# A change to a kernel

A Trainium2 kernel in raw Bass for eight cores. Each change is traced through the code before it is run; then its result is given, and at the end why.

## The inputs

From the reference program:

~~~python
D_MODEL = 1024
BATCH = 4
SEQ = 4096
DEPTH = 1
DEC_BATCH = 32
DEC_SEQ = 8
PAST_LEN = 8192
PAGE_SIZE = 128
N_DA_HEADS = 4
DA_DK = 64
DA_DV = 128
DA_WIDTH = N_DA_HEADS * DA_DV
QK_WIDTH = N_DA_HEADS * 2 * DA_DK
N_SG_GROUPS = 4
SG_CH = (D_MODEL - DA_WIDTH) // N_SG_GROUPS
SG_WIDTH = N_SG_GROUPS * SG_CH
CHUNK = 128
IN_WIDTH = 2 * QK_WIDTH + DA_WIDTH + 2 * SG_WIDTH
MIX_WIDTH = DA_WIDTH + SG_WIDTH
N_BUCKETS = 32
MAX_DISTANCE = 128
Q_BLOCK = 128
N_EXPERT_GROUPS = 4
EXPERTS_PER_GROUP = 4
N_EXPERTS = N_EXPERT_GROUPS * EXPERTS_PER_GROUP
TOP_K_IN_GROUP = 2
D_EXPERT = 512
N_MOD = 6
EPS = 1e-6
def setup_inputs(seed: int = 0) -> dict:
    key = jax.random.key(seed)
    ks = jax.random.split(key, 32)
    n_pages = PAST_LEN // PAGE_SIZE
    n_pool = (DEC_BATCH * n_pages * 5) // 4
    f32 = jnp.float32
    def nrm(k, shape, s):
        return jax.random.normal(k, shape, f32) * s
    page_table = jax.random.permutation(ks[6], n_pool)[:DEC_BATCH * n_pages]
    page_table = page_table.reshape(DEC_BATCH, n_pages).astype(jnp.int32)
    return {
        'x_prompt': nrm(ks[0], (BATCH, SEQ, D_MODEL), 1.0),
        'x_sample': nrm(ks[1], (DEC_BATCH, DEC_SEQ, D_MODEL), 1.0),
        'c_prompt': nrm(ks[2], (BATCH, D_MODEL), 1.0),
        'c_sample': nrm(ks[3], (DEC_BATCH, D_MODEL), 1.0),
        'cache_k': nrm(ks[4], (n_pool, DEPTH, PAGE_SIZE, N_DA_HEADS, 2 * DA_DK), 1.0),
        'cache_v': nrm(ks[5], (n_pool, DEPTH, PAGE_SIZE, N_DA_HEADS, DA_DV), 1.0),
        'page_table': page_table,
        'w_ada': nrm(ks[7], (DEPTH, D_MODEL, N_MOD * D_MODEL), 0.5 * D_MODEL ** -0.5),
        'b_ada': nrm(ks[8], (DEPTH, N_MOD * D_MODEL), 0.01),
        'w_in': nrm(ks[9], (DEPTH, D_MODEL, IN_WIDTH), D_MODEL ** -0.5),
        'w_o': nrm(ks[10], (DEPTH, MIX_WIDTH, D_MODEL), MIX_WIDTH ** -0.5),
        'lam_q1': nrm(ks[11], (DEPTH, DA_DK), 0.1),
        'lam_k1': nrm(ks[12], (DEPTH, DA_DK), 0.1),
        'lam_q2': nrm(ks[13], (DEPTH, DA_DK), 0.1),
        'lam_k2': nrm(ks[14], (DEPTH, DA_DK), 0.1),
        'g_subln': 1.0 + nrm(ks[15], (DEPTH, DA_DV), 0.02),
        'rel_bias': nrm(ks[16], (N_BUCKETS, N_DA_HEADS), 0.5),
        'g_sg_ln': 1.0 + nrm(ks[17], (DEPTH, N_SG_GROUPS, SG_CH), 0.02),
        'b_sg_ln': nrm(ks[18], (DEPTH, N_SG_GROUPS, SG_CH), 0.02),
        'w_s': nrm(ks[19], (DEPTH, N_SG_GROUPS, CHUNK, CHUNK), CHUNK ** -0.5),
        'b_s': 1.0 + nrm(ks[20], (DEPTH, N_SG_GROUPS, CHUNK), 0.1),
        'w_rg': nrm(ks[21], (DEPTH, D_MODEL, N_EXPERT_GROUPS), D_MODEL ** -0.5),
        'b_rg': nrm(ks[22], (DEPTH, N_EXPERT_GROUPS), 0.01),
        'w_re': nrm(ks[23], (DEPTH, D_MODEL, N_EXPERTS), D_MODEL ** -0.5),
        'b_re': nrm(ks[24], (DEPTH, N_EXPERTS), 0.01),
        'w_gate': nrm(ks[25], (DEPTH, N_EXPERTS, D_MODEL, D_EXPERT), D_MODEL ** -0.5),
        'w_up': nrm(ks[26], (DEPTH, N_EXPERTS, D_MODEL, D_EXPERT), D_MODEL ** -0.5),
        'w_down': nrm(ks[27], (DEPTH, N_EXPERTS, D_EXPERT, D_MODEL), D_EXPERT ** -0.5),
        'g_final': 1.0 + nrm(ks[28], (D_MODEL,), 0.02),
    }
~~~

## The kernel

This version passes the check below. Parts that the changes do not touch are left out, as marked.

~~~python
import numpy as np
import concourse.bass as bass
import concourse.mybir as mybir
F32 = mybir.dt.float32
BF16 = mybir.dt.bfloat16
I32 = mybir.dt.int32
AF = mybir.ActivationFunctionType
ALU = mybir.AluOpType
AX = mybir.AxisListType
_ESZ = {}
def _esz(dt):
    s = str(dt)
# ... lines 13 to 22 left out
def box(ap):
# ... lines 24 to 27 left out
    off = ap.offset
# ... lines 29 to 59 left out
class Prog:
# ... lines 61 to 113 left out
    def mm(self, out, lhsT, rhs, start=True, stop=True, **kw):
        return self._add('pe', 'c', lambda e: e.matmul(out, lhsT, rhs, start=start, stop=stop, **kw),
                         [lhsT, rhs], [out])
    def tr(self, out, in_, ident):
        return self._add('pe', 'c', lambda e: e.transpose(out, in_, ident), [in_, ident], [out])
    def act(self, out, in_, func, bias=0.0, scale=1.0, accum_out=None):
        rd = [in_]
        if not isinstance(bias, (int, float)):
            rd.append(bias)
        if not isinstance(scale, (int, float)):
            rd.append(scale)
        kw = {}
        if accum_out is not None:
            kw['accum_out'] = accum_out
        return self._add('act', 'c', lambda e: e.activation(out, in_, func, bias=bias, scale=scale, **kw),
                         rd, [out, accum_out])
    def ts(self, eng, out, in0, s1, s2=None, op0=ALU.mult, op1=None, accum_out=None):
        rd = [in0]
        if not isinstance(s1, (int, float)):
            rd.append(s1)
        if s2 is not None and not isinstance(s2, (int, float)):
            rd.append(s2)
        kw = {}
        if op1 is not None:
            kw['op1'] = op1
        if accum_out is not None:
            kw['accum_out'] = accum_out
        return self._add(eng, 'c', lambda e: e.tensor_scalar(out, in0, s1, s2, op0, **kw), rd, [out, accum_out])
    def tt(self, eng, out, in0, in1, op):
        return self._add(eng, 'c', lambda e: e.tensor_tensor(out, in0, in1, op), [in0, in1], [out])
    def stt(self, eng, out, in0, scalar, in1, op0, op1):
        rd = [in0, in1]
        if not isinstance(scalar, (int, float)):
            rd.append(scalar)
        return self._add(eng, 'c', lambda e: e.scalar_tensor_tensor(out, in0, scalar, in1, op0, op1), rd, [out])
    def copy(self, eng, out, in_):
        if eng == 'act':
            return self._add('act', 'c', lambda e: e.copy(out, in_), [in_], [out])
        return self._add(eng, 'c', lambda e: e.tensor_copy(out, in_), [in_], [out])
    def red(self, eng, out, in_, op, axis=AX.X):
        return self._add(eng, 'c', lambda e: e.tensor_reduce(out, in_, axis, op), [in_], [out])
# ... lines 155 to 158 left out
    def dma(self, q, out, in_, extra_reads=(), **kw):
        kind = 'sw' if q == 'pool' else 'dma'
        return self._add(q, kind, lambda e: e.dma_start(out=out, in_=in_, **kw), [in_] + list(extra_reads), [out])
    def custom(self, eng, kind, fn, reads, writes):
        return self._add(eng, kind, fn, reads, writes)
    def emit(self):
# ... lines 165 to 202 left out
        for op in ops:
# ... lines 204 to 217 left out
            for key, val in need.items():
# ... lines 219 to 221 left out
                op.waits.append((key, val))
                nwaits += 1
        self.stats = dict(n_ops=len(ops), n_waits=nwaits, marked=dict(cnt), n_dma=dict(di))
# ... lines 225 to 264 left out
D = 1024
EPS = 1e-6
# ... lines 267 to 275 left out
NT = 48
TPS = 12
def build_program(do_sample=True):
    nc = bass.Bass("TRN2", target_bir_lowering=False)
    def din(name, shape, dt=F32):
        return nc.dram_tensor(name, list(shape), dt, kind="ExternalInput").ap()
    def dout(name, shape, dt=F32):
        return nc.dram_tensor(name, list(shape), dt, kind="ExternalOutput").ap()
    xp = din("xp", [4096, D])
    xs = din("xs", [32, D])
    cin = din("cin", [5, D])
    w_ada = din("w_ada", [D, 6 * D])
    b_ada = din("b_ada", [1, 6 * D])
    w_in = din("w_in", [D, 2560])
# ... lines 290 to 311 left out
    gfin_in = din("gfin", [1, D])
# ... lines 313 to 325 left out
    yp = dout("yp", [2048, D])
    ys = dout("ys", [32, D])
    kp = dout("kp", [2048, 512])
# ... lines 329 to 332 left out
    x1scr = nc.dram_tensor("x1scr", [2176, D], F32, kind="Internal").ap()
    h2scr = nc.dram_tensor("h2scr", [2080, D], BF16, kind="Internal").ap()
    modscr = nc.dram_tensor("modscr", [5, 2 * D], F32, kind="Internal").ap()
    wbscr = nc.dram_tensor("wbscr", [2048, 12288], BF16, kind="Internal").ap()
    yscr = nc.dram_tensor("yscr", [NT * 128, D], F32, kind="Internal").ap()
    P = Prog(nc)
    with contextlib.ExitStack() as st:
      if True:
            def sb(name, shape, dt):
                return st.enter_context(nc.sbuf_tensor("s_" + name, list(shape), dt))
            A1 = sb("A1", [128, 52480], BF16)
            A2 = sb("A2", [128, 20480], BF16)
# ... lines 345 to 360 left out
            xt = [sb("xt%d" % i, [128, D], F32) for i in range(2)]
            sq = sb("sq", [128, D], BF16)
            cst = sb("cst", [128, 8], F32)
            xn = [sb("xn%d" % i, [128, D], BF16) for i in range(4)]
            W3 = sb("W3", [128, 13312], BF16)
            QT = A1[:, 0:8192].rearrange("p (h t) -> p h t", h=4)
            SGT = A1[:, 8192:16384].rearrange("p (g t) -> p g t", g=4)
            KT = A1[:, 16384:32768].rearrange("p (h t) -> p h t", h=4)
            VS = A1[:, 32768:49408].rearrange("p (b h c) -> p b h c", b=32, h=4)
# ... lines 370 to 377 left out
            WST = [A1[:, i * 12288:(i + 1) * 12288] for i in range(4)]
            WIN = A2[:, 0:20480].rearrange("p (k n) -> p k n", k=8)
# ... lines 380 to 385 left out
            k16s = [W3[:, 11264 + i * 512:11264 + (i + 1) * 512] for i in range(2)]
            vlbs = [W3[:, 12288 + i * 512:12288 + (i + 1) * 512] for i in range(2)]
            sgc = TAIL[:, 0:512]
            sqv = TAIL[:, 512:1024]
            us = A1[:, 51456:51584].rearrange("p (g t) -> p g t", g=4)
            gtmp = sq[:].bitcast(F32)
            wach = [A1[:, 16384 + i * 4096:16384 + (i + 1) * 4096].rearrange("p (k n) -> p k n", k=8) for i in range(3)]
            wach += [A1[:, 41216 + i * 4096:41216 + (i + 1) * 4096].rearrange("p (k n) -> p k n", k=8) for i in range(2)]
            mrow = A1[:, 30720:31744].bitcast(F32)
            bac = A1[:, 31744:32768].bitcast(F32)
            su0 = A1[:, 0:5120].bitcast(F32)
            su1 = A1[:, 5120:6400].bitcast(F32)
            su2 = A1[:, 6400:6656].bitcast(F32)
            su3 = A1[:, 8192:10240].bitcast(F32)
# ... lines 400 to 410 stand in the diff
            xnf = [W3[:, 4096 + i * 2048:4096 + (i + 1) * 2048].bitcast(F32) for i in range(3)]
            tmpf = W3[:, 11264:13312].bitcast(F32)
            xg = [W3[:, i * 1024:(i + 1) * 1024] for i in range(3)]
            xT = [W3[:, 3072 + i * 1024:3072 + (i + 1) * 1024].rearrange("p (k t) -> p k t", k=8) for i in range(2)]
            hrow = [W3[:, 5120 + i * 512:5120 + (i + 1) * 512] for i in range(2)]
            hTt = [W3[:, 6144 + i * 512:6144 + (i + 1) * 512].rearrange("p (f t) -> p f t", f=4) for i in range(2)]
            silt = [W3[:, 7168 + i * 1024:7168 + (i + 1) * 1024].bitcast(F32) for i in range(2)]
            yst = [W3[:, 9216 + i * 2048:9216 + (i + 1) * 2048].bitcast(F32) for i in range(2)]
            pall = st.enter_context(nc.psum_tensor("pb", [128, 4096], F32))
            pb = [pall[:, i * 512:(i + 1) * 512] for i in range(8)]
            pbi = [0]
            nbanks = [8]
            def nextbank():
                b = pb[pbi[0] % nbanks[0]]
                pbi[0] += 1
                return b
# ... lines 427 to 440 left out
            def pcopy(eng, out, in_):
                if eng == 'act':
                    P.act(out, in_, AF.Copy)
                else:
                    P.copy(eng, out, in_)
# ... lines 446 to 450 left out
            cint = xt[0][0:5, :]
# ... lines 452 to 454 left out
            P.dma('sp', selsb[:], sel_in)
            P.memset('dve', onesb[:], 1.0)
            P.memset('dve', cst[:, 0:1], -0.5)
            def ada_load(n):
                wa = wach[n] if n < 3 else wach[3 + n % 2]
                P.dma('pool', wa, w_ada[:, n * 512:(n + 1) * 512].rearrange("(k p) n -> p k n", p=128))
            for n in range(4):
                ada_load(n)
            for k in range(8):
                P.dma('pool', WIN[:, k, :], w_in[k * 128:(k + 1) * 128, :])
            ada_load(4)
            scs = xt[1][0:5, :]
            P.act(scs, cint, AF.Silu)
            b0 = nextbank()
            for kc in range(8):
                P.tr(b0[:, kc * 5:(kc + 1) * 5], scs[:, kc * 128:(kc + 1) * 128], idf[0:5, 0:5])
            scT = cT[:].rearrange("p (k r) -> p k r", k=8)
            P.copy('dve', scT, b0[:, 0:40].rearrange("p (k r) -> p k r", k=8))
            def ada(n):
                wa = wach[n] if n < 3 else wach[3 + n % 2]
                P.dma('sp', bac[0:5, :], b_ada[:, n * 512:(n + 1) * 512].to_broadcast([5, 512]))
                bk = nextbank()
# ... lines 477 to 484 stand in the diff
                    for j in range(4):
                        P.tr(bk2[:, j * 5:(j + 1) * 5], mrow[0:5, j * 128:(j + 1) * 128], idf[0:5, 0:5])
                    P.ts('dve', modT[:, n * 4:(n + 1) * 4, :], bk2[:, 0:20].rearrange("p (k r) -> p k r", k=4),
                         1.0 * part, None, op0=ALU.add)
                elif part in (3, 4):
                    if part == 4:
                        P.ts('dve', mrow[0:5, :], mrow[0:5, :], 1.0, None, op0=ALU.add)
                    P.dma('sp', modscr[:, (n - 6) * 512:(n - 5) * 512], mrow[0:5, :])
                else:
                    Gp, Gs = (G1p, G1s) if part == 2 else (G2p, G2s)
                    bk3 = nextbank()
                    P.mm(bk3[:], selsb[0:5, 0:128], mrow[0:5, :])
                    P.copy('dve', Gp[:, c0:c0 + 512], bk3[:])
                    bk4 = nextbank()
                    P.mm(bk4[0:32, :], selsb[0:5, 128:160], mrow[0:5, :])
                    P.copy('dve', Gs[:, c0:c0 + 512], bk4[0:32, :])
            def xload(i):
                P.dma('sp', xt[i % 2][:], xp[i * 128:(i + 1) * 128, :])
            P.dma('sp', su0, biasg)
            P.dma('sp', su1, maskg)
            P.dma('sp', sml[:, 12:16], b31_in.to_broadcast([128, 4]))
            lamt = su4[:, 0:256]
            P.dma('sp', lamt, lam4.to_broadcast([128, 256]))
            P.dma('sp', sml[:, 8:9], gsub_in)
# ... lines 509 to 512 left out
            P.dma('sp', bsSB[:], bsS_in.to_broadcast([128, 128]))
            P.dma('sp', brB[:], br_in.to_broadcast([128, 20]))
# ... lines 515 to 517 left out
            P.dma('sp', sgc, bs_in.to_broadcast([128, 512]))
# ... lines 519 to 569 left out
            def prepass(n, after=None):
                for _ in range(n):
                    e = ppi[0]
                    if e == 64:
                        return
                    ppi[0] += 1
                    P.dma('pool', wbscr[e * 32:(e + 1) * 32, :].rearrange("p (a b) -> p a b", a=6),
                          w_exp[e * 32:(e + 1) * 32, :].rearrange("p (a b) -> p a b", a=6),
                          extra_reads=[] if after is None else [after])
            def norms(src, t0, col):
                v = nsq[:].rearrange("p (h t) -> p h t", h=4)
                P.tt('dve', v, src[:, :, t0:t0 + 128], src[:, :, t0:t0 + 128], ALU.mult)
                for h in range(4):
                    P.mm(bNorm[:, col + h:col + h + 1], v[:, h, :], onesb[:, 0:1])
            def norm_blk(g, j):
                if g < 8:
                    i = g * 4 + j
                    norm_rows(xt[i % 2][:], 128, xn[j][:], xn[j][:])
                    if i + 2 < 32:
                        xload(i + 2)
                    elif i == 30:
                        P.dma('sp', xt[0][0:32, :], xs)
                elif j == 0:
                    norm_rows(xt[0][0:32, :], 32, xn[0][0:32, :], xn[0][0:32, :])
            def turn(g, dkp):
                hT = hTs[g % 2]
                bk = nextbank()
                pT = bk[:].bitcast(BF16)
                if g < 8:
                    for d2 in range(2):
                        dk = dkp * 2 + d2
                        for j in range(4):
                            P.tr(pT[:, d2 * 512 + j * 128: d2 * 512 + (j + 1) * 128], xn[j][:, dk * 128:(dk + 1) * 128], idb[:])
                    for d2 in range(2):
                        dk = dkp * 2 + d2
                        affine('act' if d2 else 'dve', hT[:, dk, :], pT[:, d2 * 512:(d2 + 1) * 512], modT[:, 8 + dk, 0:1], modT[:, dk, 0:1])
                elif dkp == 0:
                    for dk in range(8):
                        P.tr(pT[:, dk * 32:(dk + 1) * 32], xn[0][0:32, dk * 128:(dk + 1) * 128], idb[0:32, 0:32])
                    for s in range(4):
                        o_ = hT[:, :, s * 8:(s + 1) * 8]
                        f_ = gtmp[:, s * 64:(s + 1) * 64].rearrange("p (k t) -> p k t", k=8)
                        P.tt('dve', f_, pT[:, 0:256].rearrange("p (k t) -> p k t", k=8)[:, :, s * 8:(s + 1) * 8],
                             modT[:, 8:16, 1 + s:2 + s].to_broadcast([128, 8, 8]), ALU.mult)
                        P.tt('dve', o_, f_, modT[:, 0:8, 1 + s:2 + s].to_broadcast([128, 8, 8]), ALU.add)
            sti = [0]
            def stage_out(dst, bank):
                t_ = stg[sti[0] % 3]
                sti[0] += 1
                P.act(t_, bank[:], AF.Copy)
                P.dma('sp', dst, t_)
            def rows_mm(bank, hT, c0, j):
                for dk in range(8):
                    P.mm(bank[:], hT[:, dk, j * 128:(j + 1) * 128], WIN[:, dk, c0:c0 + 512], start=(dk == 0), stop=(dk == 7))
            def cols_mm(bank, hT, c0, t0):
                for h2 in range(2):
                    for dk in range(8):
                        P.mm(bank[:, h2 * 256:(h2 + 1) * 256], WIN[:, dk, c0 + h2 * 128:c0 + (h2 + 1) * 128], hT[:, dk, t0:t0 + 256],
# ... lines 628 to 633 stand in the diff
                norm_blk(0, j)
            for dkp in range(4):
                turn(0, dkp)
            for g in range(8):
                hT = hTs[g % 2]
                t0 = 2 * g * 128
                q0 = g * 512
# ... lines 641 to 676 stand in the diff
                    bk = nextbank()
                    cols_mm(bk, hT, 1536 + hh * 256, 0)
# ... lines 679 to 685 stand in the diff
                        P.mm(bk2[:, gi * 128:(gi + 1) * 128], vlbs[j][:, gi * 128:(gi + 1) * 128], wts[:, gi, :])
                    for gi in range(4):
                        P.stt('dve', gtmp[:, gi * 128:(gi + 1) * 128], bk2[:, gi * 128:(gi + 1) * 128], gT[:, gi:gi + 1],
# ... lines 689 to 701 stand in the diff
            P.dma('sp', gsgB, gsg_in.to_broadcast([32, 512]))
            P.dma('sp', bsgB, bsg_in.to_broadcast([32, 512]))
            P.memset('dve', VS[:, :, :, 128:129], 1.0)
            SK = sb("SK", [128, 4, 32], BF16)
            SVs = [xn[1 + s_ // 2][0:8, (s_ % 2) * 512:(s_ % 2 + 1) * 512] for s_ in range(4)]
            SQ = sb("SQ", [128, 4, 32], BF16)
            SGS = sb("SGS", [128, 4, 32], BF16)
            bk = nextbank()
            for dk in range(8):
                P.mm(bk[0:32, :], hT[:, dk, 0:32], WIN[:, dk, 512:1024], start=(dk == 0), stop=(dk == 7))
            P.act(stg[0][0:32, :], bk[0:32, :], AF.Copy)
# ... lines 713 to 715 left out
            pKT = bk2[:].bitcast(BF16)
# ... lines 717 to 778 left out
            def s_stage(j):
# ... lines 780 to 783 left out
                for pos in range(2):
                    pblk = _pblk(u, pos)
                    for m in range(2):
                        P.mm(ps_[:, m * 2 + pos, col0:256], KT[m * 64:(m + 1) * 64, h, pblk * 128:(pblk + 1) * 128],
                             QT[m * 64:(m + 1) * 64, h, c * 256 + col0:(c + 1) * 256])
                P.act(pt_[:, :, col0:256], ps_[:, :, col0:256], AF.Exp, bias=negC, scale=0.125)
            def bias_stage(j):
                c, h, u, sp_list = units[j]
                pt_ = PT[j % 4]
                for (pos, a, idx) in sp_list:
# ... lines 794 to 819 stand in the diff
                r = max(u - 2 * c, 0)
                pt_ = PT[j % 4]
                for qb in range(r, 2):
                    acc = pb[4 + qb]
                    for pos in range(2):
                        pblk = _pblk(u, pos)
                        for m in range(2):
                            P.mm(acc[:, m * 129:(m + 1) * 129], pt_[:, m * 2 + pos, qb * 128:(qb + 1) * 128],
# ... lines 828 to 834 stand in the diff
            def sample_steps():
                S_all = A2[:, 0:8192].bitcast(F32).rearrange("p (t c) -> p t c", c=64)
                gt_f = [A2[:, 8192 + i * 4096:8192 + (i + 1) * 4096].bitcast(F32) for i in range(3)]
                KTp = [A1[:, 49408 + i * 1024:49408 + (i + 1) * 1024].rearrange("p (x t) -> p x t", x=8) for i in range(2)]
                SBT = xn[0][:, 0:512].bitcast(F32).rearrange("p (r c) -> p r c", r=4)
                SBN = xn[0][:, 512:768].bitcast(F32)
                dsl = xn[0][:, 768:896].bitcast(F32)
                Dm = xn[0][:, 896:960].bitcast(F32)
                oc = xn[3][:, 512:768].bitcast(F32)
                QB = xn[3][:, 0:256].rearrange("p (s h c) -> p s h c", s=4, h=4)
                blkm = SMB[0:32, :]
                tmp = [xt[0][:, i * 512:(i + 1) * 512] for i in range(2)]
# ... lines 847 to 875 left out
                def gather(n):
                    if n >= len(groups):
                        return
                    table, col = groups[n]
                    dst = gt_f[n % 3]
                    off = bass.IndirectOffsetOnAxis(ap=idx[:, col:col + 1], axis=0)
                    P.custom('pool', 'sw',
                             lambda e: e.indirect_dma_start(out=dst, out_offset=None, in_=table, in_offset=off),
                             [idx[:, col:col + 1]], [dst])
# ... lines 885 to 894 left out
                for s_ in range(4):
# ... lines 896 to 934 left out
                    def probs(ch):
                        Sc = S_all[:, ch * 8:(ch + 1) * 8, :]
                        t_ = tmp[ch % 2].rearrange("p (t c) -> p t c", c=64)
# ... lines 938 to 940 left out
                    P.tt('dve', oq[0:8, :], Snew[0:8, :], MB[0:8, :], ALU.subtract)
                    P.act(Pn[0:8, :], oq[0:8, :], AF.Exp)
                    yield 0.3
                    for t in range(0, 64, 2):
# ... lines 945 to 948 left out
                        for tt_ in (t, t + 1):
                            o = (tt_ // 8) * 1024 + (tt_ % 8) * 64
                            pv = A2[:, o:o + 64]
                            P.mm(bS[0:64, :], pv, gt_b[gn % 2][:, tt_ % 4, :], start=(tt_ == 0), stop=False)
# ... lines 953 to 959 stand in the diff
                    On = tmp[0][0:64, :]
                    P.ts('dve', On, bS[0:64, :], sm2[0:64, 2:3], None, op0=ALU.mult)
                    yield 0.5
                    P.mm(bK[0:32, :], Dm[0:64, :], On)
                    ob = tmp[1][0:32, :]
                    P.tt('dve', ob, bK[0:32, :], blkm, ALU.mult)
                    P.red('dve', oc[0:32, :], ob.rearrange("p (h d) -> p d h", h=4), ALU.add)
                    P.tt('dve', osb[0:32, :], oc[0:32, :], oc[0:32, :], ALU.mult)
                    P.red('dve', sm2[0:32, 3:4], osb[0:32, :], ALU.add)
                    P.ts('dve', sm2[0:32, 4:5], sm2[0:32, 3:4], 1.0 / 128, EPS, op0=ALU.mult, op1=ALU.add)
                    P.tt('pool', sm2[0:32, 5:6], sm2[0:32, 4:5], cst[0:32, 0:1], ALU.pow)
                    yield 0.5
# ... lines 972 to 984 left out
            def b2_load(p):
                if p < 17:
                    t = seq[p]
                    if t < 16:
                        prow = _pblk(t, 0) * 128
# ... lines 990 to 996 stand in the diff
                if j < len(units):
                    usum += uw[j]
                while done < STEPS_TOTAL * usum / sum(uw):
# ... lines 1000 to 1003 left out
                if j < len(units):
                    s_stage(j)
                if 1 <= j <= len(units):
# ... lines 1007 to 1013 stand in the diff
                        P.dma('pool', WO[:, fc // 2, fc % 2, :], w_o[fc * 128:(fc + 1) * 128, :])
                    for i in range(2):
                        P.dma('sp', SH2[i], modscr[0:1, i * D:(i + 1) * D].to_broadcast([128, D]))
# ... lines 1017 to 1019 left out
            while late:
                scale_out(late.pop(0)[1])
# ... lines 1022 to 1027 left out
            rc = A2[:, 18432:20480].bitcast(F32)
# ... lines 1029 to 1070 left out
            def b2_turn(p):
# ... lines 1072 to 1074 left out
                for hf in range(2):
                    bk = nextbank()
                    for d4 in range(4):
                        dk = hf * 4 + d4
# ... lines 1079 to 1101 left out
            for i in range(20):
# ... lines 1103 to 1112 left out
                if 0 <= i - 2 < 17:
                    b2_turn(i - 2)
                lt = seq[i - 4] if 4 <= i < 19 else -1
                if 0 <= lt < 12 and lt % 4 == 3:
# ... lines 1117 to 1130 stand in the diff
                         lambda e: e.indirect_dma_start(out=dst, out_offset=None, in_=table,
                                                        in_offset=bass.IndirectOffsetOnAxis(ap=col, axis=0), **kw),
                         [col, table], [dst])
            order = [(i % 4) * TPS + i // 4 for i in range(NT)]
            banks = dict(G=[pb[0], pb[1]], U=[pb[2], pb[3]], X=[pb[4]], H=[pb[5]], Y=[pb[6], pb[7]])
            def load_x(i):
                gather(xg[i % 3], h2scr, tok[:, order[i]:order[i] + 1], False)
            def load_w(i):
                gather(WST[i % 4], wbscr, widx[:, order[i]:order[i] + 1], True)
            def x_turn(i):
                bv = banks['X'][0][:].bitcast(BF16)
# ... lines 1142 to 1155 stand in the diff
                for fc in range(4):
                    P.tr(bv[:, fc * 128:(fc + 1) * 128], hrow[i % 2][:, fc * 128:(fc + 1) * 128], idb[:])
                P.act(hTt[i % 2], bv[:, 0:512].rearrange("p (f t) -> p f t", f=4), AF.Copy)
            def down(i):
                W = WST[i % 4]
                ys_ = yst[i % 2]
                for half in range(2):
                    by = banks['Y'][half]
                    for fc in range(4):
                        P.mm(by[:], hTt[i % 2][:, fc, :], W[:, 8192 + fc * 1024 + half * 512:8192 + fc * 1024 + (half + 1) * 512],
                             start=(fc == 0), stop=(fc == 3))
                    if half == 0:
                        P.copy('dve', ys_[:, 0:512], by[:])
                    else:
                        P.act(ys_[:, 512:1024], by[:], AF.Copy)
                t = order[i]
# ... lines 1172 to 1227 stand in the diff
    B = 17
    at = [0]
    def buf(n):
        a = RW[:, at[0]:at[0] + n]
        at[0] += n
        return a
    valid = rc[:, 0:1]
    pcol = rc[:, 1:2]
    prio = rc[:, 4:8].rearrange("p (a j) -> p a j", a=1)
    thr = rc[:, 8:25].rearrange("p (a j) -> p a j", a=1)
    tid = rc[:, 32:80].rearrange("p (t a) -> p t a", a=1)
    sthr = rc[:, 80:129].rearrange("p (a t) -> p a t", a=1)
# ... lines 1240 to 1283 left out
    P.mm(Rv, lstr, M, start=True, stop=False)
# ... lines 1285 to 1304 left out
    slot = buf(34)
# ... lines 1306 to 1309 left out
    sloti = buf(34).bitcast(I32)
    P.copy('dve', sloti, slot)
    cmpw = RB[:, 512:512 + 1536].bitcast(F32).rearrange("p (t e) -> p t e", e=16)
    P.tt('dve', cmpw, tid.to_broadcast([128, NT, 16]), tend.rearrange("p (a e) -> p a e", a=1).to_broadcast([128, NT, 16]), ALU.is_ge)
    ev = buf(NT)
    P.red('dve', ev, cmpw, ALU.add)
    P.ts('dve', ev, ev, 15.0, None, op0=ALU.min)
    same = buf(NT)
    ev4 = ev.rearrange("p (s t) -> p s t", s=4)
    same4 = same.rearrange("p (s t) -> p s t", s=4)
    P.memset('dve', same, 0.0)
    P.tt('dve', same4[:, :, 1:TPS], ev4[:, :, 1:TPS], ev4[:, :, 0:TPS - 1], ALU.is_equal)
# ... lines 1322 to 1334 stand in the diff
    bL = nextbank()
    Lv = bL[:, 0:2 * NT]
    ohp = [RB[:, 5632 + i * 128:5632 + (i + 1) * 128] for i in range(16)]
    for i in range(34):
        o = ohp[i % 16]
        P.ts('dve', o, iotab, slot[:, i:i + 1], None, op0=ALU.is_equal)
        P.mm(Lv, o, hl[:, i, :, :], start=(i == 0), stop=(i == 33))
    lo = buf(NT)
    P.copy('dve', lo, bL[:, NT:2 * NT])
    tok = buf(NT).bitcast(I32)
    P.stt('dve', tok, bL[:, 0:NT], 128.0, lo, ALU.mult, ALU.add)
    return w1, w2, sloti, tok, widx
# ... lines 1347 to 1356 left out
def kernel(x_prompt, x_sample, c_prompt, c_sample, cache_k, cache_v, page_table,
# ... lines 1358 to 1360 left out
    A = lambda a: np.ascontiguousarray(np.asarray(a))
# ... lines 1362 to 1366 left out
    nc, P = _CACHE[key]
# ... lines 1368 to 1415 left out
    shared = dict(
        w_ada=A(w_ada)[0], b_ada=A(b_ada), w_in=A(w_in)[0], w_o=A(w_o)[0], lam4=lam4,
# ... lines 1418 to 1445 left out
    for c in range(NCORES):
# ... lines 1447 to 1451 left out
        xb = x_prompt[b].reshape(32, 128, D)
# ... lines 1453 to 1463 left out
        bg = np.stack([rel_bias[bk] for bk in bks], axis=0)
        bg = np.ascontiguousarray(np.transpose(bg, (1, 0, 3, 2)).reshape(128, 5 * 4 * 128)).astype(f32)
        mg = np.ascontiguousarray(np.transpose(np.stack(mks, 0), (1, 0, 2)).reshape(128, 5 * 128)).astype(f32)
        m = dict(shared)
        m.update(xp=xpc, xs=np.ascontiguousarray(x_sample[4 * c:4 * c + 4].reshape(32, D)), cin=cinc, biasg=bg, maskg=mg)
# ... lines 1469 to 1476 left out
    kp = np.zeros((4, 1, 4096, 4, 128), f32)
# ... lines 1478 to 1495 left out
~~~

## The check

Each version is built for the chip and then run in the instruction-level simulator with its race detector on. The run must end, and the outputs must be finite and agree with the reference within bounds. A version can fail by a data race, a semaphore race, a deadlock, NaN or inf, wrong values, a read of memory that it has not written, or a refusal by the build. The simulator fills memory that was never written with NaN and refuses most reads of bytes that still belong to an earlier tile. The race detector takes semaphore waits and drains, with what follows from them, as order. Queue order serves between TensorE's matmuls and transposes, except in the row-tile case below; on another engine it does not order a compute instruction's write after an earlier compute instruction's read, whatever the distance. It also counts as data races, when nothing orders them, two engines on one PSUM bank and 32-partition quadrant, reads included; two matmuls from different row tiles of one tiling mode into one bank and quadrant; and two Pool instructions in which different Q7 cores both read or both write the same 16 partitions, the cores being counted from each operand's start partition. A wait on an engine's compute instruction covers its earlier compute instructions. Most reads of SBUF or PSUM bytes last written under another tensor's name are refused, padding included.

## Change 1, to the kernel above

~~~diff
--- before.py
+++ after.py
@@ -400,11 +400,10 @@
             su4 = A1[:, 10240:12288].bitcast(F32)
             PT = [W3[:, i * 1024:(i + 1) * 1024].rearrange("p (m q) -> p m q", m=4) for i in range(4)]
             gt_b = [W3[:, 4096 + i * 2048:4096 + (i + 1) * 2048].rearrange("p (r d) -> p r d", r=4) for i in range(2)]
-            epo = [W3[:, 8192 + i * 256:8192 + (i + 1) * 256].bitcast(F32) for i in range(8)]
-            epe = [W3[:, 10240 + i * 16:10240 + (i + 1) * 16].bitcast(F32) for i in range(8)]
-            epa = [W3[:, 10368 + i * 516:10368 + (i + 1) * 516].bitcast(F32) for i in range(2)]
-            ept = W3[:, 11400:11656].bitcast(F32)
-            epq = W3[:, 11656:11912].bitcast(F32)
+            o4 = [W3[:, 8192 + i * 1024:8192 + (i + 1) * 1024].bitcast(F32).rearrange("p (h c) -> p h c", h=4) for i in range(4)]
+            epe = [W3[:, 12288 + i * 32:12288 + (i + 1) * 32].bitcast(F32) for i in range(4)]
+            ept = W3[:, 12416:12672].bitcast(F32)
+            epq = gtmp
             aoT = [W3[:, 10240 + i * 512:10240 + (i + 1) * 512].rearrange("p (h t) -> p h t", h=4) for i in range(2)]
             x1b = [W3[:, i * 2048:(i + 1) * 2048].bitcast(F32) for i in range(2)]
             x1b += [A2[:, 4096 + i * 2048:4096 + (i + 1) * 2048].bitcast(F32) for i in range(2)]
@@ -477,8 +476,8 @@
                 for kc in range(8):
                     P.mm(bk[0:5, :], scT[:, kc, :], wa[:, kc, :], start=(kc == 0), stop=(kc == 7))
                 P.tt('dve', mrow[0:5, :], bk[0:5, :], bac[0:5, :], ALU.add)
-                if n >= 4 and n + 1 < 12:
-                    ada_load(n + 1)
+                if n >= 4 and n + 2 < 12:
+                    ada_load(n + 2)
                 part, c0 = n // 2, (n % 2) * 512
                 if part < 2:
                     bk2 = nextbank()
@@ -628,6 +627,7 @@
                              start=(dk == 0), stop=(dk == 7))
             for n in range(4):
                 ada(n)
+            ada_load(5)
             xload(0)
             xload(1)
             for j in range(4):
@@ -641,36 +641,46 @@
                 own_kt = []
                 for j in range(2):
                     bk = nextbank()
+                    rows_mm(bk, hT, 512, j)
+                    P.copy('dve', k16s[j], bk[:])
+                    stage_out(kp[t0 + j * 128:t0 + (j + 1) * 128, :], bk)
+                for j in range(2):
+                    bk = nextbank()
                     rows_mm(bk, hT, 2048, j)
                     ln_groups(bk[:], 128, vlbs[j])
                     norm_blk(g + 1, j)
-                for j in range(2):
-                    bk = nextbank()
-                    rows_mm(bk, hT, 512, j)
-                    P.copy('dve', k16s[j], bk[:])
-                    stage_out(kp[t0 + j * 128:t0 + (j + 1) * 128, :], bk)
-                    norm_blk(g + 1, 2 + j)
                 for hh in range(2):
                     bk = nextbank()
                     cols_mm(bk, hT, 512 + hh * 256, 256)
-                    P.copy('dve', KT[:, hh * 2:hh * 2 + 2, q0 + 256:q0 + 512], bk[:].rearrange("p (h t) -> p h t", h=2))
+                    P.act(KT[:, hh * 2:hh * 2 + 2, q0 + 256:q0 + 512], bk[:].rearrange("p (h t) -> p h t", h=2), AF.Copy)
                 bk2 = nextbank()
                 pKT = bk2[:].bitcast(BF16)
                 for j in range(2):
                     for h in range(4):
                         P.tr(pKT[:, j * 512 + h * 128:j * 512 + (h + 1) * 128], k16s[j][:, h * 128:(h + 1) * 128], idb[:])
-                    P.act(KT[:, :, q0 + j * 128:q0 + (j + 1) * 128], pKT[:, j * 512:(j + 1) * 512].rearrange("p (h t) -> p h t", h=4), AF.Copy)
-                prepass(2 if g else 0, KT[:, 3, q0:q0 + 256])
+                P.act(KT[:, :, q0:q0 + 256].rearrange("p h (j t) -> p h j t", j=2),
+                      pKT.rearrange("p (j h t) -> p h j t", j=2, h=4), AF.Copy)
+                if g:
+                    prepass(1 if g < 4 else 2, KT[:, 3, q0:q0 + 256])
                 for j in range(4):
                     bk = nextbank()
                     rows_mm(bk, hT, 1024, j)
-                    P.copy('dve', VS[:, g * 4 + j, :, 0:128], bk[:].rearrange("p (h c) -> p h c", h=4))
                     if j < 2:
                         stage_out(vp[t0 + j * 128:t0 + (j + 1) * 128, :], bk)
+                        norm_blk(g + 1, 2 + j)
+                    P.copy('dve', VS[:, g * 4 + j, :, 0:128], bk[:].rearrange("p (h c) -> p h c", h=4))
+                    if g:
+                        norms(KT, q0 - 512 + j * 128, (g - 1) * 16 + j * 4)
+                if g < 4:
+                    ada(4 + 2 * g)
                 for hh in range(2):
                     bk = nextbank()
                     cols_mm(bk, hT, hh * 256, 0)
                     P.act(QT[:, hh * 2:hh * 2 + 2, t0:t0 + 256], bk[:].rearrange("p (h t) -> p h t", h=2), AF.Copy)
+                    if g:
+                        norms(QT, t0 - 256 + hh * 128, 128 + (g - 1) * 8 + hh * 4)
+                if g:
+                    prepass(1 if g < 4 else 2, QT[:, 3, t0:t0 + 256])
                 turn(g + 1, 0)
                 turn(g + 1, 1)
                 for hh in range(2):
@@ -679,7 +689,6 @@
                     P.act(SGT[:, hh * 2:hh * 2 + 2, t0:t0 + 256], bk[:].rearrange("p (h t) -> p h t", h=2), AF.Copy)
                 turn(g + 1, 2)
                 turn(g + 1, 3)
-                prepass(2 if g else 0, QT[:, 3, t0:t0 + 256])
                 for j in range(2):
                     bk2 = nextbank()
                     for gi in range(4):
@@ -689,13 +698,12 @@
                               sgc[:, gi * 128:(gi + 1) * 128], ALU.mult, ALU.add)
                     sv = SGT[:, :, t0 + j * 128:t0 + (j + 1) * 128]
                     P.tt('dve', sv, gtmp.rearrange("p (g t) -> p g t", g=4), sv, ALU.mult)
-                for j in range(4):
-                    norms(KT, q0 + j * 128, g * 16 + j * 4)
-                for j in range(2):
-                    norms(QT, t0 + j * 128, 128 + g * 8 + j * 4)
                 if g < 4:
-                    ada(4 + 2 * g)
                     ada(5 + 2 * g)
+            for j in range(4):
+                norms(KT, 7 * 512 + j * 128, 7 * 16 + j * 4)
+            for j in range(2):
+                norms(QT, 14 * 128 + j * 128, 128 + 56 + j * 4)
             hT = hTs[0]
             k16 = k16s[0]
             gsgB, bsgB = xt[1][0:32, 0:512], xt[1][0:32, 512:1024]
@@ -794,26 +802,25 @@
                     pv = pt_[:, :, a:a + 128].rearrange("p (m s) q -> p m s q", m=2)[:, :, pos, :]
                     P.tt('dve', pv, pv,
                          EB[:, idx, h:h + 1, :].to_broadcast([128, 2, 128]), ALU.mult)
-            epi = [0]
             def epilogue(c, h, qb):
-                k = epi[0]
-                epi[0] += 1
-                av = epa[k % 2]
-                P.copy('dve', av[:, 0:258], pb[4 + qb][:, 0:258])
-                acc = av[:, 0:258].rearrange("p (m x) -> p m x", m=2)
-                o_, e_ = epo[k % 8], epe[k % 8]
+                acc = pb[4 + qb][:, 0:258].rearrange("p (m x) -> p m x", m=2)
+                k = (c % 2) * 2 + qb
+                o_, e_ = o4[k], epe[k]
                 P.recip(e_[:, 0:2], acc[:, :, 128])
                 P.tt('dve', e_[:, 2:3], e_[:, 1:2], neglam, ALU.mult)
                 P.ts('dve', ept, acc[:, 0, 0:128], e_[:, 0:1], None, op0=ALU.mult)
-                P.stt('dve', o_, acc[:, 1, 0:128], e_[:, 2:3], ept, ALU.mult, ALU.add)
-                P.tt('dve', epq, o_, o_, ALU.mult)
-                P.red('dve', e_[:, 3:4], epq, ALU.add)
-                P.ts('dve', e_[:, 4:5], e_[:, 3:4], 1.0 / 128, EPS, op0=ALU.mult, op1=ALU.add)
-                P.tt('pool', e_[:, 5:6], e_[:, 4:5], cst[:, 0:1], ALU.pow)
+                P.stt('dve', o_[:, h, :], acc[:, 1, 0:128], e_[:, 2:3], ept, ALU.mult, ALU.add)
+                if h < 3:
+                    return None
+                P.tt('dve', epq.rearrange("p (h c) -> p h c", h=4), o_, o_, ALU.mult)
+                P.red('dve', e_[:, 4:8], epq.rearrange("p (h c) -> p h c", h=4), ALU.add)
+                P.ts('dve', e_[:, 8:12], e_[:, 4:8], 1.0 / 128, EPS, op0=ALU.mult, op1=ALU.add)
+                P.tt('pool', e_[:, 12:16], e_[:, 8:12], cst[:, 0:1].to_broadcast([128, 4]), ALU.pow)
                 t = c * 2 + qb
-                return (QT[:, h, t * 128:(t + 1) * 128], o_, e_[:, 5:6])
+                return (QT[:, :, t * 128:(t + 1) * 128], o_, e_[:, 12:16])
             def scale_out(item):
-                P.ts('dve', item[0], item[1], item[2], None, op0=ALU.mult)
+                out, o_, r = item
+                P.tt('dve', out, o_, r.rearrange("p (h a) -> p h a", a=1).to_broadcast([128, 4, 128]), ALU.mult)
             late = []
             def av_stage(j):
                 c, h, u, sp_list = units[j]
@@ -828,7 +835,9 @@
                                  VS[:, pblk, h, 0:129], start=(u == 0 and pos == 0 and m == 0),
                                  stop=(u == 2 * c + qb and pos == 1 and m == 1))
                 if u >= 2 * c:
-                    late.append((j + 4, epilogue(c, h, r)))
+                    item = epilogue(c, h, r)
+                    if item:
+                        late.append((j + 4, item))
                 while late and late[0][0] <= j:
                     scale_out(late.pop(0)[1])
             SAO = sb("SAO", [128, 4, 32], BF16)
@@ -953,7 +962,7 @@
                             P.mm(bK[0:64, 0:1], pv, onesb[:, 0:1], start=(tt_ == 0), stop=False)
                         if t % 4 == 2:
                             gn += 1
-                        yield 0.6
+                        yield 0.85
                     P.mm(bS[0:64, :], Pn[0:8, :], SVs[s_], start=False, stop=True)
                     P.mm(bK[0:64, 0:1], Pn[0:8, :], onesb[0:8, 0:1], start=False, stop=True)
                     P.recip(sm2[0:64, 2:3], bK[0:64, 0:1])
@@ -990,7 +999,7 @@
                         P.dma('sp', xbf[p % 4], xp[prow:prow + 128, :])
                     else:
                         P.dma('sp', xbf[p % 4][0:32, :], xs)
-            STEPS_TOTAL = 4 * (33 + 1.2 + 19.2 + 1.6)
+            STEPS_TOTAL = 4 * (33 + 1.2 + 27.2 + 1.6)
             uw = [1.0 if u < 2 * c + 1 else 0.6 for (c, h, u, sp) in units]
             usum, done = 0.0, 0.0
             for j in range(len(units) + 2):
@@ -1007,7 +1016,7 @@
                     bias_stage(j - 1)
                 if j >= 2:
                     av_stage(j - 2)
-                if j % 12 == 11:
+                if j % 10 == 9:
                     prepass(1)
                 if j == jlate:
                     for fc in range(8):
@@ -1117,14 +1126,19 @@
                     b2_lgturn(lt)
                 if i >= 8:
                     prepass(1, LG[:, (i - 8) // 4 * 4, :])
-            gfinA = xn[0][:].bitcast(F32)
-            gfinB = xn[1][:].bitcast(F32)
-            P.dma('sp', gfinA, gfin_in[:, 0:512].to_broadcast([128, 512]))
-            P.dma('sp', gfinB, gfin_in[:, 512:1024].to_broadcast([128, 512]))
             RB = A2[:, 0:8192]
             HL = A1[:, 49152:49152 + 34 * 2 * NT].rearrange("p (i k t) -> p i k t", k=2, t=NT)
             routed = router(P, LG, RW, RB, HL, rc, lstr, iotab, onesb, nextbank)
             w1, w2, slots, tok, widx = routed
+            gfinF = A2[:, 16384:18432].bitcast(F32)
+            P.dma('sp', gfinF, gfin_in.to_broadcast([128, D]))
+            x1r = [A2[:, i * 2048:(i + 1) * 2048].bitcast(F32) for i in range(4)]
+            def x1_load(blk):
+                if blk < 17:
+                    rows = 128 if blk < 16 else 32
+                    P.dma('sp', x1r[blk % 4][0:rows, :], x1scr[blk * 128:blk * 128 + rows, :])
+            for blk in range(4):
+                x1_load(blk)
             def gather(dst, table, col, skip):
                 kw = dict(bounds_check=2047, oob_is_err=False) if skip else {}
                 P.custom('pool', 'sw',
@@ -1142,14 +1156,17 @@
                 for dk in range(8):
                     P.tr(bv[:, dk * 128:(dk + 1) * 128], xg[i % 3][:, dk * 128:(dk + 1) * 128], idb[:])
                 P.copy('dve', xT[i % 2], bv.rearrange("p (k t) -> p k t", k=8))
-            def gate_up(i):
+            def half(i, bank, off):
                 W = WST[i % 4]
+                for dk in range(8):
+                    P.mm(bank[:], xT[i % 2][:, dk, :], W[:, off + dk * 512:off + (dk + 1) * 512],
+                         start=(dk == 0), stop=(dk == 7))
+            def gate(i):
+                half(i, banks['G'][i % 2], 0)
+            def up(i):
                 bg, bu = banks['G'][i % 2], banks['U'][i % 2]
-                for (bank, off) in ((bg, 0), (bu, 4096)):
-                    for dk in range(8):
-                        P.mm(bank[:], xT[i % 2][:, dk, :], W[:, off + dk * 512:off + (dk + 1) * 512],
-                             start=(dk == 0), stop=(dk == 7))
                 P.act(silt[i % 2], bg[:], AF.Silu)
+                half(i, bu, 4096)
                 P.tt('dve', hrow[i % 2], silt[i % 2], bu[:], ALU.mult)
             def h_turn(i):
                 bv = banks['H'][0][:].bitcast(BF16)
@@ -1172,56 +1189,63 @@
                 P.dma('sp', yscr[t * 128:(t + 1) * 128, :], ys_)
                 if i + 4 < NT:
                     load_w(i + 4)
+            load_w(0)
             load_x(0)
-            load_w(0)
             load_x(1)
             for i in range(1, 4):
                 load_w(i)
             x_turn(0)
-            gate_up(0)
+            gate(0)
+            up(0)
             x_turn(1)
             load_x(2)
             load_x(3)
             for i in range(NT):
                 if i + 1 < NT:
-                    gate_up(i + 1)
+                    gate(i + 1)
                 h_turn(i)
+                if i + 1 < NT:
+                    up(i + 1)
                 if i + 2 < NT:
                     x_turn(i + 2)
                 if i + 4 < NT:
                     load_x(i + 4)
                 down(i)
-            FB = [[A1[:, (j * 5 + k) * 2048:(j * 5 + k + 1) * 2048].bitcast(F32) for k in range(5)] for j in range(3)]
+            FB = [[A1[:, (j * 4 + k) * 2048:(j * 4 + k + 1) * 2048].bitcast(F32) for k in range(4)] for j in range(4)]
+            stats = {}
             def fin_load(blk):
-                rows = 128 if blk < 16 else 32
-                f = FB[blk % 3]
-                P.dma('sp', f[2][0:rows, :], x1scr[blk * 128:blk * 128 + rows, :])
-                for k in range(2):
-                    gather(f[k][0:rows, :], yscr, slots[0:rows, k * 17 + blk:k * 17 + blk + 1], False)
-            def finalize(blk):
+                if blk < 17:
+                    rows = 128 if blk < 16 else 32
+                    for k in range(2):
+                        gather(FB[blk % 4][k][0:rows, :], yscr, slots[0:rows, k * 17 + blk:k * 17 + blk + 1], False)
+            def fin_sum(blk):
                 rows = 128 if blk < 16 else 32
                 Gt = G2p if blk < 16 else G2s
-                y1, y2, xb, t_, o_ = [a_[0:rows, :] for a_ in FB[blk % 3]]
+                y1, y2, t_, o_ = [a_[0:rows, :] for a_ in FB[blk % 4]]
                 P.act(t_, y1, AF.Copy, scale=w1[0:rows, blk:blk + 1])
                 P.stt('dve', t_, y2, w2[0:rows, blk:blk + 1], t_, ALU.mult, ALU.add)
                 P.tt('dve', t_, t_, Gt[0:rows, :], ALU.mult)
-                P.tt('dve', t_, t_, xb, ALU.add)
+                P.tt('dve', t_, t_, x1r[blk % 4][0:rows, :], ALU.add)
+                x1_load(blk + 4)
                 s = sscols(4)
+                stats[blk] = s
                 P.act(sq[0:rows, :], t_, AF.Square, accum_out=s[0:rows, 0:1])
                 P.act(s[0:rows, 1:2], s[0:rows, 0:1], AF.Sqrt, bias=EPS, scale=1.0 / D)
+            def fin_out(blk):
+                rows = 128 if blk < 16 else 32
+                t_, o_ = [a_[0:rows, :] for a_ in FB[blk % 4][2:4]]
+                s = stats.pop(blk)
                 P.recip(s[0:rows, 2:3], s[0:rows, 1:2])
-                P.stt('dve', o_[:, 0:512], t_[:, 0:512], s[0:rows, 2:3], gfinA[0:rows, :], ALU.mult, ALU.mult)
-                P.stt('dve', o_[:, 512:1024], t_[:, 512:1024], s[0:rows, 2:3], gfinB[0:rows, :], ALU.mult, ALU.mult)
-                if blk < 16:
-                    P.dma('sp', yp[blk * 128:(blk + 1) * 128, :], o_)
-                else:
-                    P.dma('sp', ys, o_)
-            fin_load(0)
-            fin_load(1)
-            for blk in range(17):
-                if blk + 2 < 17:
-                    fin_load(blk + 2)
-                finalize(blk)
+                P.stt('dve', o_, t_, s[0:rows, 2:3], gfinF[0:rows, :], ALU.mult, ALU.mult)
+                P.dma('sp', yp[blk * 128:(blk + 1) * 128, :] if blk < 16 else ys, o_)
+            for blk in range(3):
+                fin_load(blk)
+            for blk in range(18):
+                if blk < 17:
+                    fin_sum(blk)
+                if blk:
+                    fin_out(blk - 1)
+                fin_load(blk + 3)
       P.emit()
     return nc, P
 def router(P, LG, RW, RB, hl, rc, lstr, iotab, onesb, nextbank):
@@ -1322,13 +1346,13 @@
     P.ts('dve', ev, ev, 128.0, pcol, op0=ALU.mult, op1=ALU.add)
     widx = buf(NT).bitcast(I32)
     P.stt('dve', widx, same, 4096.0, ev, ALU.mult, ALU.add)
-    ge = RB[:, 512:512 + 3332].bitcast(F32).rearrange("p (i t) -> p i t", t=NT + 1)
-    slot3 = slot.rearrange("p (i a) -> p i a", a=1)
-    P.tt('dve', ge, slot3.to_broadcast([128, 34, NT + 1]), sthr.to_broadcast([128, 34, NT + 1]), ALU.is_ge)
+    oht = RB[:, 3904:3904 + 1632].rearrange("p (i t) -> p i t", t=NT)
+    ti = buf(34).bitcast(I32)
     tix = buf(34)
-    P.red('dve', tix, ge[:, :, 1:NT + 1], ALU.add)
-    oht = RB[:, 3904:3904 + 1632].rearrange("p (i t) -> p i t", t=NT)
-    P.tt('dve', oht, ge[:, :, 0:NT], ge[:, :, 1:NT + 1], ALU.subtract)
+    P.ts('dve', ti, sloti, 7, None, op0=ALU.arith_shift_right)
+    P.copy('dve', tix, ti)
+    P.tt('dve', oht, tix.rearrange("p (i a) -> p i a", a=1).to_broadcast([128, 34, NT]),
+         rc[:, 32:80].rearrange("p (a t) -> p a t", a=1).to_broadcast([128, 34, NT]), ALU.is_equal)
     P.stt('dve', slot, tix, -128.0, slot, ALU.mult, ALU.add)
     P.tt('dve', hl[:, :, 0, :], oht, bidx.to_broadcast([128, 34, NT]), ALU.mult)
     P.ts('dve', hl[:, :, 1, :], oht, pcol, None, op0=ALU.mult)
~~~

### Trace

1. Hunks, in order.
- W3 views: `o4` 8192:12288, `epe` 12288:12416, `ept` 12416:12672, and `epq` on `sq`.
- `ada` prefetches two ahead; `ada_load(5)` is added after `ada(3)`.
- Projection loop: row products reordered, one ACT copy for the KT transposes, `norms` delayed by one group, `prepass` counts changed.
- Epilogue: reads PSUM directly and batches four heads.
- Sample weights become 0.85 and 27.2; the attention `prepass` moves from `j % 12 == 11` to `j % 10 == 9`.
- `gfinF` and `x1r` are placed in A2; `gate_up` is split; the final phase uses four slots.
- Router: tile index by integer shift, with one more `buf(34)`.

2. Does `ada_load` overwrite a live slot? `ada_load(3)` fills wach[4] and `ada_load(4)` fills wach[3]. `ada_load(5)` refills wach[4] after `ada(3)` has been issued. `ada(4)` issues load 6 into wach[3] after its own matmuls, and `ada(9)` issues load 11 into wach[4]. Loads 5 to 11 each occur once. wach[3] starts at A1 41216; VS blocks 12 to 15 (g=3) end at 32768+16*520=41088. KT reaches `mrow` (h=3, t=2048) only at g=4, after `ada(11)`. The slots hold.

3. KT copy. Destination `"p h (j t) -> p h j t"` is [128,4,2,128]. Source `"p (j h t) -> p h j t"` is also [128,4,2,128], with strides h=128 and j=512, matching where the transposes wrote. It reads PSUM bf16, which ACT may do at element alignment.

4. Delayed norms. At g=1, KT columns 0..511 go to bNorm columns 0..15; at g=7, the starting column is 96. The tail adds 112..127. QT at g=1 starts at 128, at g=7 at 176, and the tail adds 184..191. All 192 columns are written once. Each matmul is a complete group, so clearing has_written bits harms nothing (the Trainium skill's PSUM page: only bits are cleared, not data).

5. How many `prepass` slices are issued? Each slice copies 32 rows, `wbscr[e * 32:(e + 1) * 32, :]`, and 2048 rows need e=0..63.
- Old, projection: two calls of 2 for g=1..7, 28 slices.
- Units: c=0..7, four heads, u=0..2c+1 (the stop condition `u == 2 * c + qb`). The sum of 2c+2 is 72, times 4 is 288. The loop runs j=0..289.
- Old, attention: j=11, 23, ..., 287, 24 slices.
- Tail: `if i >= 8: prepass(1, ...)` for i=8..19, 12 slices.
- Old total: 28+24+12 = 64, exactly the number needed, which also supports the unit count.

6. New count. For g=1..3 there are two calls of 1, 6 slices. For g=4..7 there are two calls of 2, 16 slices. Attention: j=9, 19, ..., 289, 29 slices, since 289 is below 290. Tail: 12. The total is 6+16+29+12 = 63. The change removed six slices from the projection and added five in attention. `ppi[0]` ends at 63, so e=63, rows 2016..2047, has no writer in the printed lines. Another `prepass` could stand in the left-out lines, but the old exact total of 64 speaks against one.

7. Are those rows read? `ts('dve', ev, ev, 128.0, pcol, mult, add)` makes row = expert*128 + partition. `P.ts('dve', ev, ev, 15.0, None, op0=ALU.min)` clamps every tile beyond the used ones to expert 15. Expert 15 therefore reads rows 1920..2047 when it has tiles, and partitions 96..127 take rows 2016..2047. `load_w` gathers them into `WST[i % 4]`; the skip `same*4096` only drops repeats of one expert. With 2080 tokens, two choices each and random routing, expert 15 receives tokens. wbscr is an Internal DRAM tensor, so those rows hold the NaN fill. `half` contracts over all 128 partitions, so every gate value of such a tile becomes NaN, then `silt`, `hrow`, `yst`, yscr and yp.

8. Epilogue. `k = (c % 2) * 2 + qb` is reused two values of `c` later; if heads run inside c, the `late` item at j+4 has been drained by then. `epe` holds 16 fp32 and columns 12:16 fit. `stt` has one PSUM input and one SBUF input, so VectorE's limit of one PSUM tensor is kept. Reads of pb[4+qb] are registered by `_add`, so the next accumulating matmul can be ordered behind them. The unit order and the other users of W3 11912:12672 and `sq` are left out.

9. Router. `sloti` is written before the shift; slot>>7 gives the tile, and rc 32:80 holds the tile ids, so `is_equal` gives the same one-hot. `slot` is reduced only afterwards. The growth of 34 columns in RW depends on its left-out size.

10. MoE loop. `gate(i+1)` needs xT[(i+1)%2], turned one trip earlier. `up(i+1)` writes the other hrow from the one `h_turn(i)` reads. `load_w(i + 4)` follows `down(i)`'s reads. That closes.

11. Final phase. FB ends at 16*2048=32768, inside A1. At blk=0, `fin_load(3)` fills slot 3. At blk=1, `fin_out(0)` precedes `fin_load(4)` into slot 0. `x1_load(blk + 4)` follows the read of x1r. At blk=17 only `fin_out(16)` runs. `x1r` covers RB after its last reader, the `ohp` matmuls; gfinF ends at 18432, where `rc` begins. Where RW lies is not printed.

12. Weighing. The missing 64th slice is independent of the schedule and affects any tile of expert 15. The space and aliasing questions rest on unseen lines. It is a read of never-written DRAM, but the copying DMA carries the NaN fill onward, so the expected symptom is NaN in the expert products and then in yp. A refusal at the gather itself is the nearest alternative. The forecast is failure through NaN.

Verdict before the run: it produces NaN or inf (chance of passing: 14 in 100).

### Result

The version produced NaN or inf.

~~~text
NonfiniteError: wbscr has 393216 nan elements, 25% of the runs that the gather moves
~~~

## Trying a fix

Steps 6 and 7 found it: 63 slices leave `wbscr` rows 2016..2047 unwritten. The message's 393216 elements are 32 rows of 12288, and 25% is 32 of 128 gathered rows. One more slice is needed; group 3 supplies it without disturbing the attention spacing.

~~~diff
--- before.py
+++ after.py
@@ -681,5 +681,5 @@
                         norms(QT, t0 - 256 + hh * 128, 128 + (g - 1) * 8 + hh * 4)
                 if g:
-                    prepass(1 if g < 4 else 2, QT[:, 3, t0:t0 + 256])
+                    prepass(1 if g < 3 else 2, QT[:, 3, t0:t0 + 256])
                 turn(g + 1, 0)
                 turn(g + 1, 1)
~~~

The calls after `QT` now give 1, 1, 2, 2, 2, 2, 2 slices, so the projection issues 23; with 29 in attention and 12 in the tail that makes 64, and e=63 is written before the first `load_w`. The extra DMA touches only DRAM and waits on a written part of `QT`. What remains is a fault hidden behind the gather: the split expert loop, the four-slot final phase, or a race over the aliased space in A2, W3 or `sq`. Chance of passing: 84 in 100.

The patched version passed the check.

The pass confirms that the 64th slice was what was missing; the patched version was not run on a chip. The patch cures the fault by issuing the copy. It gives up one of the slices the change had moved out of the projection, at g=3. The same bound in the call that names `KT`, or one more call after the tail loop, would serve too. No hunk was tested alone.

## Why change 1 failed

The rule comes from the code: `prepass` advances `ppi[0]` by one for each slice of 32 rows, and the later gathers may read all 2048 rows, so all call sites together must reach 64. Too many calls are harmless, because `if e == 64` returns; one too few leaves rows unwritten. Before the change the sites added up to exactly 64, with nothing to spare, and that alone protected the gathers.

A chip would be harmed too (not run): nothing in the failing version writes those rows of the Internal tensor, so the contraction would take arbitrary weights for a quarter of expert 15's gathered rows. The outputs suffer where a routed tile uses expert 15; a tile that is only clamped to it serves no token.

The trace in hindsight. The forecast of NaN was right, and steps 5 to 7 decided it.

Step 12 is false on place: "the expected symptom is NaN in the expert products and then in yp". The check stopped on `wbscr` at the gather itself, which the step ranked as the nearest alternative. Step 7's chain, "every gate value of such a tile becomes NaN" and on to yp, is false of this run for the same reason: the gather was stopped before any product used the rows.

The result settles step 6's doubt, since no left-out `prepass` supplied the slice, and step 7's belief that expert 15's rows are read; it does not show whether a routed tile or one clamped by `min` read them. Step 8 (other users of `sq` and W3), step 9 (size of RW) and step 11 (place of RW) rested on left-out lines. The patched version keeps those hunks as they were and passed, so in the simulator none of them brought a further fault.

To carry over. When a change alters the trip conditions of calls that advance a shared counter, such as `prepass`, add up all call sites again over their real loop ranges and compare the sum with the slices the later gathers read.
